# A change to a kernel

A Trainium2 kernel in raw Bass. Each change is traced through the code before it is run; then its result is given, and at the end why.

## The inputs

From the reference program:

~~~python
D_MODEL = 1024
BATCH = 1
SEQ = 256
DEPTH = 2
DEC_BATCH = 1
DEC_SEQ = 256
PAST_LEN = 128
HEAD_DIM = 64
N_Q_HEADS = 8
N_KV_HEADS = 2
Q_PER_KV = N_Q_HEADS // N_KV_HEADS
ATTN_WIDTH = N_Q_HEADS * HEAD_DIM
KV_WIDTH = N_KV_HEADS * HEAD_DIM
WINDOW = 128
ATTN_BLOCK = 128
KEY_SPAN = ATTN_BLOCK + 2 * WINDOW
ROPE_THETA = 10000.0
SSD_HEADS = 16
SSD_HEAD_DIM = 64
SSD_WIDTH = SSD_HEADS * SSD_HEAD_DIM
SSD_GROUPS = 2
SSD_HEADS_PER_GROUP = SSD_HEADS // SSD_GROUPS
SSD_STATE = 128
SSD_CONV = 5
SSD_CHUNK = 128
XBC_WIDTH = SSD_WIDTH + 2 * SSD_GROUPS * SSD_STATE
MIX_WIDTH = ATTN_WIDTH + SSD_WIDTH
IN_PROJ_WIDTH = ATTN_WIDTH + 2 * KV_WIDTH + SSD_WIDTH + XBC_WIDTH + 2 * SSD_HEADS
D_FF = 2816
FFN_CONV = 3
DEEPNORM_ALPHA = (2 * DEPTH) ** 0.25
DEEPNORM_BETA = (8 * DEPTH) ** -0.25
EPS = 1e-5
MASK_VALUE = -1e30
kernel_name = "hymba_style_bidir_ssd_swa_encoder"
_drawn_inputs = setup_inputs
def setup_inputs(seed: int = 0) -> dict:
    key = jax.random.key(seed)
    ks = jax.random.split(key, 24)
    f32 = jnp.float32
    nrm = lambda k, shape: jax.random.normal(k, shape, dtype=f32)
    dt0 = jnp.exp(jax.random.uniform(ks[9], (DEPTH, 2, SSD_HEADS), dtype=f32,
                                     minval=math.log(1e-3), maxval=math.log(1e-1)))
    return {
        "x_prompt": nrm(ks[0], (BATCH, SEQ, D_MODEL)),
        "x_sample": nrm(ks[1], (DEC_BATCH, DEC_SEQ, D_MODEL)),
        "ln_in_g": 1.0 + 0.02 * nrm(ks[2], (D_MODEL,)),
        "ln_in_b": 0.02 * nrm(ks[3], (D_MODEL,)),
        "w_in": nrm(ks[4], (DEPTH, D_MODEL, IN_PROJ_WIDTH)) * D_MODEL ** -0.5,
        "attn_sink": 0.5 * nrm(ks[5], (DEPTH, N_Q_HEADS)),
        "ssd_conv_w": nrm(ks[6], (DEPTH, SSD_CONV, XBC_WIDTH)) * SSD_CONV ** -0.5,
        "ssd_conv_b": 0.02 * nrm(ks[7], (DEPTH, XBC_WIDTH)),
        "ssd_a_log": jnp.log(jax.random.uniform(ks[8], (DEPTH, 2, SSD_HEADS), dtype=f32, minval=1.0, maxval=16.0)),
        "ssd_dt_bias": dt0 + jnp.log(-jnp.expm1(-dt0)),
        "ssd_d": 1.0 + 0.02 * nrm(ks[10], (DEPTH, SSD_HEADS)),
        "ssd_norm_g": 1.0 + 0.02 * nrm(ks[11], (DEPTH, SSD_WIDTH)),
        "w_out": nrm(ks[12], (DEPTH, MIX_WIDTH, D_MODEL)) * (MIX_WIDTH ** -0.5 * DEEPNORM_BETA),
        "ln1_g": 1.0 + 0.02 * nrm(ks[13], (DEPTH, D_MODEL)),
        "ln1_b": 0.02 * nrm(ks[14], (DEPTH, D_MODEL)),
        "w_up": nrm(ks[15], (DEPTH, D_MODEL, 2 * D_FF)) * D_MODEL ** -0.5,
        "ffn_conv_w": nrm(ks[16], (DEPTH, FFN_CONV, D_FF)) * FFN_CONV ** -0.5,
        "ffn_conv_b": 0.02 * nrm(ks[17], (DEPTH, D_FF)),
        "w_down": nrm(ks[18], (DEPTH, D_FF, D_MODEL)) * (D_FF ** -0.5 * DEEPNORM_BETA),
        "ln2_g": 1.0 + 0.02 * nrm(ks[19], (DEPTH, D_MODEL)),
        "ln2_b": 0.02 * nrm(ks[20], (DEPTH, D_MODEL)),
    }
def setup_inputs(seed=0):
    import zlib
    import numpy as np
    out = dict(_drawn_inputs(seed))
    spreads = {}
    factors = {'attn_sink': 8.0,
     'ssd_conv_b': 4.431,
     'ssd_d': 8.0,
     'ssd_norm_g': 6.741,
     'ffn_conv_b': 8.0}
    for name, (base, spread) in spreads.items():
        noise = np.random.default_rng([zlib.crc32(name.encode()), seed]).standard_normal(out[name].shape)
        drawn = base * np.exp(spread * noise) if base else spread * noise
        out[name] = __import__('jax').numpy.asarray(drawn.astype(out[name].dtype))
    for name, factor in factors.items():
        out[name] = (out[name] * factor).astype(out[name].dtype)
    return out
~~~

## The kernel

This version passes the check below. Parts that the changes do not touch are left out, as marked.

~~~python
from contextlib import ExitStack
import functools
import numpy as np
import concourse.bass as bass
from concourse import mybir
F32 = mybir.dt.float32
F32R = mybir.dt.float32r
ALU = mybir.AluOpType
ACT = mybir.ActivationFunctionType
AX_X = mybir.AxisListType.X
P = 128
DEPTH, D_MODEL, SEQ, NSEQ = 2, 1024, 256, 2
TOK = NSEQ * SEQ
BLK = 128
NBLK = TOK // BLK
HEAD = 64
QPK = 4
SSD_HEADS, SSD_WIDTH, STATE = 16, 1024, 128
HPG = 8
D_FF = 2816
CT = D_MODEL // P
FT = D_FF // P
ALPHA = (2 * DEPTH) ** 0.25
EPS = 1e-5
MASK = -1e30
SCALE = HEAD ** -0.5
U_DT = 0
U_K, U_V, U_Q = 1, 2, 3
U_CONV = 7
N_CONV = 12
U_Z = U_CONV + N_CONV
U_OUT = 27
N_OUT = 12
U_UP = U_OUT + N_OUT
U_DOWN = U_UP + 2 * FT
UNITS = U_DOWN + FT
RING = 5
AHEAD = RING - 1
BY_DMA = range(11, 31)
SILU_POOL = (1, 2, 3, 6, 7)
SQ = 32
LAST = 3
FINAL = 4
PM = {}
PF = {}
def _columns(table, widths):
    at = 0
    for name, w in widths:
        table[name] = (at, at + w)
        at += w
    return at
PM_W = _columns(PM, [("conv_w", N_CONV * 5), ("conv_b", N_CONV), ("norm_g", CT), ("sink", 8),
                     ("a_log", 32), ("dt_bias", 32), ("d_col", CT)])
PF_W = _columns(PF, [("conv_w", FT * 3), ("conv_b", FT), ("ln1_g", CT), ("ln1_b", CT),
                     ("ln2_g", CT), ("ln2_b", CT)])
CN = {}
CN_W = _columns(CN, [("ident", P), ("eps", 1), ("ln_g", CT), ("ln_b", CT), ("upper", P), ("lower", P), ("after", P),
                     ("before", P), ("cos", SEQ), ("sin", SEQ),
                     ("delta", HPG), ("neg_low", 1), ("is_a", 1), ("is_b", 1), ("a_of", 2), ("b_of", 2), ("cap_fwd", P), ("cap_bwd", P), ("fold", 32)])
PAIRS = [(g, t) for g in range(2) for t in range(NBLK)]
PRODS = [(i, kind) for i in range(len(PAIRS)) for kind in ("fwd", "bwd", "off")]
CN_HEAD = CN["upper"][0]
ATTN = [(t, m) for t in range(NBLK) for m in range(2)]
A0 = 8
AV_AT = {A0 + 6: 0, A0 + 9: 1}
AS_AT_RUN = 6
AHEAD_OF_RUN = 13 + AHEAD
AS_PAIR = 2
CB_AT = {12: (0, 1), 13: (2,), 15: (3,)}
TOP = float(np.finfo(np.float32).max)
def mixer_schedule():
    steps = []
    for n in range(U_OUT):
        i = n - A0
        if n in AV_AT:
            steps += [("AVP", AV_AT[n])] + [("AV", 4 * AV_AT[n] + a) for a in range(4)]
        steps += [("G", n), ("E", n)]
        if n == 2:
            steps += [("QH", 4)]
        if U_Q < n < U_Q + 5:
            steps += [("QH", n - U_Q - 1)]
        if n == 18:
            steps += [("SE", 0)]
        if U_Z <= n < U_OUT - 1:
            steps += [("SW", n - U_Z)]
        if i == AS_PAIR:
            steps += [("AS", i), ("AS", i + 1)]
        elif 0 <= i < 8 and i != AS_PAIR + 1:
            steps += [("AS", i)]
        if 0 <= i < 8:
            steps += [("AM", i)]
        if n - 1 - U_CONV in SILU_POOL:
            steps += [("SIL2", n - 1 - U_CONV)]
            if n - 1 - U_CONV >= 4:
                steps += [("XS", n - 1 - U_CONV)]
        if i == 8:
            steps += [("PT", 7), ("SIL2", n - 1 - U_CONV), ("XS", n - 1 - U_CONV)]
        j = n - 2 - U_CONV
        if n in CB_AT:
            steps += [("CB", c) for c in CB_AT[n]]
        if 4 <= j < N_CONV:
            steps += [("T", j)]
        if U_CONV < n < U_Z - 1:
# ... lines 104 to 196 left out
SCHED = mixer_schedule()
FIRST_BANK = 2
PAIR_BANK = (2, 0, 4, 6)
TP_BANKS = ((2, 3, 0, 1), (4, 5, 6, 7))
NORMS = 2 * DEPTH + 1
def unit_bank(n):
    return FIRST_BANK + n if n < 2 else n % 2
def trunk(nc, x_in, units, pm_d, pf_d, cn_d, gb_d, h_d, y_d):
    ctx = ExitStack()
    with ctx:
        def sb(name, shape, dt=F32):
            return ctx.enter_context(nc.sbuf_tensor(name, shape, dt))
        def sem(name):
            return ctx.enter_context(nc.semaphore(name))
        STEP = 2048
        sb("to_step", [P, -(-nc.sbuf_base // STEP) * STEP - nc.sbuf_base], mybir.dt.uint8)
        raw = sb("raw", [P, RING, 1024])
        wlo = nc.alloc_sbuf_tensor_at("wlo", [P, RING, 1024], F32R, offset=nc.sbuf_base - RING * 4096)
        whi = sb("whi", [P, RING, 1024], F32R)
        hhi = sb("hhi", [P, CT, TOK], F32R)
        hlo = sb("hlo", [P, CT, TOK], F32R)
        KB = 1024
        ARENA_KB = 106
# ... lines 220 to 226 left out
        st = sb("st", [P, NBLK, 4])
# ... lines 228 to 235 left out
        less_sink = sb("less_sink", [P, 2 * QPK])
        def at(name, kb, shape, dtype=F32, start=None):
            return nc.alloc_sbuf_tensor_at(name, shape, dtype, offset=(base if start is None else start) + int(kb * KB))
        hb = at("hb", 0, [P, NBLK, D_MODEL], start=base_h)
        ha = at("ha", 0, [P, NBLK, D_MODEL])
# ... lines 241 to 283 left out
        ps = ctx.enter_context(nc.psum_tensor("ps", [P, 8, 512], F32))
        def f(view):
            return view.bitcast(F32)
        def cst(name, lo=0, hi=None):
            a, b = CN[name]
            return cn[:, a + lo:(b if hi is None else a + hi)]
        def pmc(name, lo=0, hi=None):
            a, b = PM[name]
            return pm[:, a + lo:(b if hi is None else a + hi)]
# ... lines 293 to 313 left out
        xd_done, seg_full = sem("xd_done"), sem("seg_full")
        exp_done, w_sum, w_done, wo_done = sem("exp_done"), sem("w_sum"), sem("w_done"), sem("wo_done")
        own_full, capped = sem("own_full"), sem("capped")
        y_sum, gated = sem("y_sum"), sem("gated")
        as_const, as_full, as_max = sem("as_const"), sem("as_full"), sem("as_max")
        as_exp, as_den, as_norm = sem("as_exp"), sem("as_den"), sem("as_norm")
        pt_done, ah_done, al_done = sem("pt_done"), sem("ah_done"), sem("al_done")
        rms_sq, rms_pair, rms_mm, rms_std = sem("rms_sq"), sem("rms_pair"), sem("rms_mm"), sem("rms_std")
        rms_high, rms_low = sem("rms_high"), sem("rms_low")
        ssd_normed, sh_done, sl_done = sem("ssd_normed"), sem("sh_done"), sem("sl_done")
        acc_done, ln_sum, ln_mu, ln_var = sem("acc_done"), sem("ln_sum"), sem("ln_mu"), sem("ln_var")
        ln_std, ln_rstd, ln_normed = sem("ln_std"), sem("ln_rstd"), sem("ln_normed")
        ln_table, ln_half = sem("ln_table"), sem("ln_half")
        tp_full, fm_even, fm_odd, ln_hi = sem("tp_full"), sem("fm_even"), sem("fm_odd"), sem("ln_hi")
        h_spilled, h_loaded, gb_loaded, affined = sem("h_spilled"), sem("h_loaded"), sem("gb_loaded"), sem("affined")
        y_scaled, y_ready = sem("y_scaled"), sem("y_ready")
        low_minus = sem("low_minus")
        low_added = [sem(f"low_added{k}") for k in range(RING)]
        h_low, h_lows, entry_low = sem("h_low"), sem("h_lows"), sem("entry_low")
        entry_cols, entry_tp = sem("entry_cols"), sem("entry_tp")
        glu_center, glu_taps, glu_silu = sem("glu_center"), sem("glu_taps"), sem("glu_silu")
        glu_done, glu_hi, glu_ready = sem("glu_done"), sem("glu_hi"), sem("glu_ready")
        aux_use, aux_free, aux_counted = {}, [], {}
        def take(use, free, counted, key, releases, counts=True):
            use[key] = len(free)
            free.append(releases)
            if counts:
                counted[key] = len(counted) + 1
        n_t = 0
        for what, i in SCHED:
            aux = lambda key, rel, c=True: take(aux_use, aux_free, aux_counted, key, rel, c)
            if what == "DTT":
                aux(("DTT", 0), [(dtx_done, 1, 1)])
# ... lines 347 to 357 left out
            elif what == "AVP":
                aux(("AVP", i, "first"), [(al_done, 8, 4 * i + 4)], False)
                aux(("AVP", i), [(al_done, 8, 4 * i + 4)])
            elif what == "RS" and i == 0:
                aux(("RS", 0), [(rms_std, 1, 1)], False)
            elif what == "SD":
                aux(("SD", i), [(y_sum, 8, i + 1)])
        AUX_N = len(aux_counted)
        def aux_bank(key):
            return 6 + aux_use[key] % 2
        def wait_aux_free(eng, L, key):
            n = aux_use[key] - 2
            if n >= 0:
                for s, per, count in aux_free[n]:
                    eng.wait_ge(s, L * per + count)
        def wait_aux_full(eng, L, key):
            eng.wait_ge(aux_full, L * AUX_N + aux_counted[key])
        def unit(L, n):
            return L * UNITS + n
        def by_dma(m):
            return m < DEPTH * UNITS and m % UNITS in BY_DMA
        def splits(m):
            return sum(not by_dma(n) for n in range(m))
        def adds(m):
            return sum(by_dma(n) for n in range(m))
        def wait_split(eng, m):
            if by_dma(m):
                eng.wait_ge(low_added[m % RING], 16 * sum(by_dma(n) and n % RING == m % RING for n in range(m + 1)))
            else:
                eng.wait_ge(unit_split, splits(m + 1))
        def wait_high(eng, idx, s, j):
            eng.wait_ge(ln_hi, (idx * NSEQ + s) * 4 + j + 1)
        def wait_low(eng, idx, s, j):
            if idx == 0 and s == 0:
                eng.wait_ge(entry_low, j + 1)
            elif idx == 0:
                eng.wait_ge(h_low, j + 1)
            elif j < 2:
                eng.wait_ge(h_low, (idx * NSEQ + s) * 2 + j + 1)
            else:
                eng.wait_ge(h_lows, ((idx - 1) * NSEQ + s) * 2 + j - 1)
        def summed(idx, t):
            return idx * NBLK + max(idx - 1, 0) + t + 1 + (1 if idx and t == NBLK - 1 else 0)
        def transposed(s, c):
            return ps[:, TP_BANKS[s][c // 2], (c % 2) * SEQ:(c % 2 + 1) * SEQ]
        def pair_of(x, s, j):
            return x[:, 2 * j:2 * j + 2, token_cols(s)]
        def dt_raw(m):
            return raw[:, m % RING, 0:CT * 32].rearrange("p (c n) -> p c n", n=32)
        def dt_part(w, m, low):
            return w[:, m % RING, :].rearrange("p (c n) -> p c n", n=P)[:, :, 32 * low:32 * low + 32]
        def token_cols(s):
            return slice(s * SEQ, (s + 1) * SEQ)
        def query_key(x, k, i):
            return x[:, i, :] if i < QPK else k[:]
        def score_bank(i):
            return 4 if i == AS_PAIR + 1 else 2
        def valued(n):
            return ps[:, 4 + n % 4, 0:2 * QPK * SQ].rearrange("p (j t q) -> p j t q", j=QPK, q=SQ)
        def attended(x, n):
            b, a = divmod(n, 4)
            return x[:, 0:QPK, b * SEQ:(b + 1) * SEQ].rearrange("p j (t q) -> p j t q", t=2)[:, :, :, a * SQ:(a + 1) * SQ]
        def norm_columns(idx):
            if idx == 0:
                return cst("ln_g"), cst("ln_b")
            which = "ln1" if idx % 2 else "ln2"
            (g0, g1), (b0, b1) = PF[which + "_g"], PF[which + "_b"]
            return pf[:, g0:g1], pf[:, b0:b1]
        block = ctx.enter_context(nc.Block())
        @block.sync
        def _(sp_eng):
            def load(m):
                if m >= RING:
                    sp_eng.wait_ge(unit_used, m - RING + 1)
                if m % UNITS == U_DT:
                    sp_eng.dma_start(raw[:, m % RING, 0:CT * 32], units[m][:, 0:CT * 32]).then_inc(raw_loaded[m % RING], 16)
                else:
                    sp_eng.dma_start(raw[:, m % RING, :], units[m]).then_inc(raw_loaded[m % RING], 16)
            def load_gb(idx):
                sp_eng.dma_start(gb[:], gb_d[idx].unsqueeze(0).broadcast_to((P, 2, D_MODEL))).then_inc(gb_loaded, 16)
            for t in range(2):
                sp_eng.dma_start(hb[:, t, :], x_in[t]).then_inc(x_loaded[t], 16)
            sp_eng.dma_start(cn[:, 0:CN_HEAD], cn_d[:, 0:CN_HEAD]).then_inc(cn_head, 16)
            load(0)
            load(1)
            for t in range(2, NBLK):
                sp_eng.dma_start(hb[:, t, :], x_in[t]).then_inc(x_loaded[t], 16)
            load(2)
            sp_eng.dma_start(cn[:, CN_HEAD:CN_W], cn_d[:, CN_HEAD:CN_W]).then_inc(cn_loaded, 16)
            for m in range(3, RING):
                load(m)
            for L in range(DEPTH):
                for n in range(UNITS):
                    if n == U_OUT + RING:
# ... lines 452 to 455 left out
                        sp_eng.wait_ge(h_spilled, L * 16 + 16)
                        sp_eng.dma_start(ha[:], h_d).then_inc(h_loaded, 16)
                    if unit(L, n) >= RING:
                        load(unit(L, n))
                    if n == RING + 3:
                        sp_eng.wait_ge(ln_normed, L * 2 * NBLK + NBLK)
                        sp_eng.dma_start(h_d, hb[:]).then_inc(h_spilled, 16)
                    if n == U_CONV + RING:
                        sp_eng.wait_ge(v_done, L + 1)
# ... lines 465 to 469 left out
                    if n == U_DOWN + RING + 1:
                        wait_low(sp_eng, 2 * L + 1, 1, 1)
                        wait_low(sp_eng, 2 * L + 1, 1, 3)
                        load_gb(2 * L + 1)
            sp_eng.wait_ge(affined, (NORMS - 1) * 2 * NBLK)
            load_gb(NORMS - 1)
            for t in range(NBLK):
                for half in range(2):
                    cols = slice(half * 512, (half + 1) * 512)
                    sp_eng.wait_ge(y_ready, 2 * t + half + 1)
                    sp_eng.dma_start(y_d[t][:, cols], hb[:, t, cols]).then_inc(y_stored, 16)
            sp_eng.wait_ge(y_stored, NBLK * 2 * 16)
        @block.gpsimd
        def _(pool):
            def lows(idx):
                for s in range(NSEQ):
                    first = idx == 0 and s == 0
                    for j in () if idx == 0 and s else range(4) if first else (2, 3):
                        pool.wait_ge(ln_hi, (idx * NSEQ + s) * 4 + j + 1)
                        nc.gpsimd.tensor_tensor(pair_of(hlo, s, j), hfm[:, 2 * j:2 * j + 2, :], f(pair_of(hhi, s, j)),
                                                ALU.subtract).then_inc(entry_low if first else h_lows, 1)
            nc.gpsimd.memset(avg[:], 1.0 / D_MODEL).then_inc(avg_set, 1)
            for L in range(DEPTH):
                if L:
# ... lines 494 to 506 left out
                for what, i in SCHED:
                    if (what in ("S", "SH") and i != AHEAD_OF_RUN or what == "LA") and by_dma(unit(L, i - 1)):
                        m = unit(L, i - 1)
                        pool.wait_ge(low_minus, adds(m + 1))
                        pool.dma_start(wlo[:, m % RING, :], units[m], accum_op=ALU.add).then_inc(low_added[m % RING], 16)
                    elif what == "AN":
                        pool.wait_ge(as_den, L * 8 + i + 1)
# ... lines 514 to 547 left out
        def _(act):
            A = nc.scalar.activation
            def split(m):
                if m < DEPTH * UNITS:
                    act.wait_ge(raw_loaded[m % RING], (m // RING) * 16 + 16)
                    if m % UNITS == U_DT:
                        A(dt_part(whi, m, 0), dt_raw(m), ACT.Copy).then_inc(unit_hi, 1)
                    else:
                        A(whi[:, m % RING, :], raw[:, m % RING, :], ACT.Copy).then_inc(unit_hi, 1)
                    if by_dma(m):
                        act.wait_ge(unit_hi, m + 1)
                        A(wlo[:, m % RING, :], f(whi[:, m % RING, :]), ACT.Copy, scale=-1.0).then_inc(low_minus, 1)
            def squares(idx, t):
                act.wait_ge(ln_mu, (idx - 1) * NBLK + t + 1)
                A(junk[:], hb[:, t, :], ACT.Square, bias=st[:, t, 1:2], accum_out=st[:, t, 2:3]).then_inc(ln_var, 1)
                act.wait_ge(ln_var, (idx - 1) * NBLK + t + 1)
                A(st[:, t, 3:4], st[:, t, 2:3], ACT.Sqrt, scale=1.0 / D_MODEL, bias=cst("eps")).then_inc(ln_std, 1)
            def root_first(t):
                act.wait_ge(ln_sum, t + 1)
                A(st[:, t, 3:4], st[:, t, 2:3], ACT.Sqrt, bias=cst("eps")).then_inc(ln_std, 1)
            def wide(idx, s, j):
                gam, bet = norm_columns(idx)
# ... lines 570 to 573 left out
                if idx:
                    act.wait_ge(affined, idx * 2 * NBLK)
                if s:
                    wait_low(act, idx, 0, j)
# ... lines 578 to 580 left out
            def high(idx, s, j):
                if j % 2:
                    act.wait_ge(fm_odd, (idx * NSEQ + s) * 4 + j + 1)
                else:
                    act.wait_ge(fm_even, (idx * NSEQ + s) * 4 + j + 2)
                A(pair_of(hhi, s, j), hfm[:, 2 * j:2 * j + 2, :], ACT.Copy).then_inc(ln_hi, 1)
            def highs(idx, s):
                wide(idx, s, 1)
                high(idx, s, 0)
                high(idx, s, 1)
                high(idx, s, 2)
                wide(idx, s, 3)
                high(idx, s, 3)
# ... lines 594 to 607 left out
            def root_table():
                A(spare[:], cst("eps"), ACT.Sqrt).then_inc(ln_table, 1)
# ... lines 610 to 624 left out
            for L in range(DEPTH):
                act.wait_ge(pm_loaded, L * 16 + 16)
                for what, i in SCHED:
# ... lines 628 to 685 left out
                    elif what == "SM":
# ... lines 687 to 689 left out
                        for d in range(2):
                            rows = slice(d * 64, d * 64 + 64)
                            src = ps[rows, aux_bank(("AO", 0)), :].rearrange("p (a b s) -> p a b s", b=2, s=P)[:, :, d, :]
                            A(off_hi[rows, :, :], src, ACT.Copy).then_inc(off_high, 1)
                    elif what == "T":
                        wait_aux_full(act, L, ("T", i))
# ... lines 696 to 722 left out
                    elif what == "AX":
# ... lines 724 to 726 left out
                        for j in range(QPK):
                            A(sc[i % 2][:, j, :], ps[:, score_bank(i) + j // 2, (j % 2) * SEQ:(j % 2 + 1) * SEQ], ACT.Exp, scale=SCALE,
                              bias=ast[:, i % 2, 1, j:j + 1], accum_out=ast[:, i % 2, 3, j:j + 1])
                        A(ast[:, i % 2, 4, :], ast[:, i % 2, 2, :], ACT.Exp).then_inc(as_exp, 1)
                    elif what == "AV":
                        wait_aux_full(act, L, ("AVP", i // 4))
# ... lines 733 to 776 left out
        def _(pe):
            mm = nc.tensor.matmul
            def three(out, slot, cols, xhi, xlo, start, stop):
                mm(out, whi[:, slot, cols], xhi, start=start, stop=False)
                mm(out, whi[:, slot, cols], xlo, start=False, stop=False)
                return mm(out, wlo[:, slot, cols], xhi, start=False, stop=stop)
            def by_columns(slot, bank, between=None):
                for c in range(CT):
                    if between and c == CT // 2:
                        between()
                    last = three(ps[:, bank, :], slot, slice(c * P, (c + 1) * P), hhi[:, c, :], hlo[:, c, :],
                                 c == 0, c == CT - 1)
                last.then_inc(unit_used, 1)
            def in_reach(a):
                near = P // SQ
                both = [(kb, slice(0, 2)) for kb in range(a, near + a + 1)]
                first = [(kb, slice(0, 1)) for kb in range(a)]
                second = [(kb, slice(1, 2)) for kb in range(near + a + 1, 2 * near)]
                return both + first + second
            def values(L, b):
                pe.wait_ge(v_spread, (L + 1) * 256)
                pe.wait_ge(pt_done, L * 8 + 4 * b + 4)
                pe.wait_ge(as_exp, L * 8 + 4)
                wait_aux_free(pe, L, ("AVP", b, "first"))
                wait_aux_free(pe, L, ("AVP", b))
                if b:
                    pe.wait_ge(al_done, L * 8 + 4)
                rounds = [in_reach(a) for a in range(P // SQ)]
                for n in range(SEQ // SQ):
                    for a in range(P // SQ):
                        rows = slice(a * SQ, (a + 1) * SQ)
                        kb, seen = rounds[a][n]
                        for g in range(2):
                            last = mm(valued(a)[g * HEAD:(g + 1) * HEAD, :, seen, :],
                                      v_rep[rows, b * (SEQ // SQ) + kb, g * HEAD:(g + 1) * HEAD],
                                      p_t[rows, :, kb, 2 * g:2 * g + 2, seen, :],
                                      start=n == 0, stop=n == SEQ // SQ - 1, skip_group_check=True)
                last.then_inc(aux_full, 1)
            def scores(L, i):
                t, m = ATTN[i]
                if i < 2:
                    pe.wait_ge(qk_low, L * 5 + (5 if i else 3))
                if i and i != AS_PAIR + 1:
                    pe.wait_ge(as_exp, L * 8 + i)
                keys = token_cols(t // 2)
                for n in range(2):
                    for q, k in ((ahi, k_hi), (alo, k_hi), (ahi, k_lo)):
                        for g in range(2):
                            rows = slice(g * HEAD, (g + 1) * HEAD)
                            last = mm(ps[:, score_bank(i) + g, n * SEQ:(n + 1) * SEQ],
                                      q[rows, 2 * m + n, t * BLK:(t + 1) * BLK], k[rows, keys],
                                      start=q is ahi and k is k_hi, stop=k is k_lo, skip_group_check=True)
                last.then_inc(as_full, 1)
            def run(L, i):
                values(L, AV_AT[i])
                if i - A0 == AS_AT_RUN:
                    scores(L, i - A0)
            def keep_warm(n, bank):
                for _ in range(n):
                    mm(ps[:, bank, 0:P], avg[:], avg[:], start=True, stop=True)
            def part(idx, used, n, s, kind, tiles):
                slot, bank = (used + n) % RING, (FIRST_BANK, FIRST_BANK + 1, 0)[n]
                for c in tiles:
                    x = (hlo if kind == "hi lo" else hhi)[:, c, token_cols(s)]
                    w = (wlo if kind == "lo hi" else whi)[:, slot, c * P:(c + 1) * P]
                    out = ps[:, bank, token_cols(s)]
                    if n == 0 and idx % 2 == 0:
                        out, w = ps[0:64, bank, token_cols(s)], whi[:, slot, c * P:c * P + 64]
                    stop = c == CT - 1 and kind == ("hi lo" if n == 0 and idx % 2 == 0 else "lo hi")
                    last = mm(out, w, x, start=c == 0 and kind == "hi hi" and not (s and (idx or n == 2)), stop=stop,
                              skip_group_check=True)
                    if s and stop:
                        last.then_inc(unit_used, 1)
            def low_weights(used, n, tiles):
                slot, bank = (used + n) % RING, (FIRST_BANK, FIRST_BANK + 1, 0)[n]
                for c in tiles:
                    last = mm(ps[:, bank, :], wlo[:, slot, c * P:(c + 1) * P], hhi[:, c, :], start=False,
                              stop=c == CT - 1, skip_group_check=True)
                    if c == CT - 1:
                        last.then_inc(unit_used, 1)
# ... lines 857 to 915 left out
            def first_units(idx, used):
# ... lines 917 to 931 left out
                for n in range(2):
                    part(idx, used, n, 0, "hi lo", (4, 5))
                wait_low(pe, idx, 0, 3)
                for n in range(2):
                    for kind in ("hi hi", "hi lo"):
                        part(idx, used, n, 0, kind, (6, 7))
                transposes(idx, 2)
                transposes(idx, 3)
                wait_split(pe, used + 2)
                for kind in ("hi hi", "hi lo"):
                    part(idx, used, 2, 0, kind, range(CT))
                for kind, ready in (("hi hi", wait_high), ("hi lo", wait_low)):
                    for j in range(2):
                        ready(pe, idx, 1, j)
                        for n in range(2):
                            part(idx, used, n, 1, kind, (2 * j, 2 * j + 1))
                for n in split_units:
                    part(idx, used, n, 1, "lo hi", range(4))
                second_half(idx, used)
            def transposes(idx, t):
                s = t // 2
                pe.wait_ge(ln_normed, idx * NBLK + t + 1)
                pe.wait_ge(ln_sum, summed(idx, 2 * s + 1))
                for c in range(CT):
                    last = nc.tensor.transpose(transposed(s, c)[:, (t % 2) * BLK:(t % 2 + 1) * BLK],
                                               hb[:, t, c * P:(c + 1) * P], ident)
                last.then_inc(tp_full, 1)
            def three_rows(bank, slot, xhi, xlo, start, stop):
                t, half = divmod(bank, 2)
                rows, cols = slice(t * BLK, (t + 1) * BLK), slice(half * 512, (half + 1) * 512)
                mm(ps[:, bank, :], xhi[:, rows], whi[:, slot, cols], start=start, stop=False)
                mm(ps[:, bank, :], xlo[:, rows], whi[:, slot, cols], start=False, stop=False)
                return mm(ps[:, bank, :], xhi[:, rows], wlo[:, slot, cols], start=False, stop=stop)
            def by_rows(slot, xhi, xlo, start=False, before=None, banks=range(8), ends=True):
                for b in banks:
                    if before and b in before:
                        pe.wait_ge(*before[b])
                    last = three_rows(b, slot, xhi, xlo, start, False)
                if ends:
                    last.then_inc(unit_used, 1)
            def last_units(idx, units3):
                for t in range(NBLK):
                    if t == NBLK - 1:
                        transposes(idx, 0)
                        transposes(idx, 1)
                        for half in range(2):
                            for j, (slot, xhi, xlo) in enumerate(units3):
                                last = three_rows(2 * t + half, slot, xhi, xlo, False, j == LAST - 1)
                                if half:
                                    last.then_inc(unit_used, 1)
                            if half == 0:
                                last.then_inc(acc_done, 1)
                        continue
                    for j, (slot, xhi, xlo) in enumerate(units3):
                        for half in range(2):
                            last = three_rows(2 * t + half, slot, xhi, xlo, False, j == LAST - 1)
                    last.then_inc(acc_done, 1)
            def final_units(units4, used):
                for t in range(NBLK):
                    for half in range(2):
                        for j, (slot, xhi, xlo) in enumerate(units4):
                            if t == 0 and half == 0:
                                wait_split(pe, used + j)
                            last = three_rows(2 * t + half, slot, xhi, xlo, False, j == FINAL - 1)
                        if half or t == NBLK - 1:
                            last.then_inc(acc_done, 1)
            pe.wait_ge(avg_set, 1)
            keep_warm(18, 7)
            pe.wait_ge(cn_head, 16)
            for half in range(2):
                for t in range(2):
                    pe.wait_ge(ln_normed, 2 if t and half else 1)
                    if t and not half:
                        pe.wait_ge(entry_cols, 1)
                    for c in range(4 * half, 4 * half + 4):
                        last = nc.tensor.transpose(transposed(0, c)[:, t * BLK:(t + 1) * BLK], hb[:, t, c * P:(c + 1) * P], ident)
                    if half:
                        last.then_inc(tp_full, 1)
# ... lines 1010 to 1012 left out
            for L in range(DEPTH):
                for what, i in SCHED:
# ... lines 1015 to 1122 left out
                    elif what == "SB":
                        g, t = PAIRS[i]
                        if i == 0:
                            pe.wait_ge(as_const, 1)
                            pe.wait_ge(own_done, L * 2 + 2)
                            pe.wait_ge(as_exp, L * 8 + 8)
                            pe.wait_ge(al_done, L * 8 + 8)
                        else:
# ... lines 1131 to 1170 left out
                    elif what == "RS":
# ... lines 1172 to 1174 left out
                        pe.wait_ge(rms_low, L + 1)
                        mm(ps[:, aux_bank((what, i)), :], avg_r[:], rms_lo[:], start=False, stop=True).then_inc(rms_mm, 1)
                first_units(2 * L + 1, unit(L, U_UP))
                for k in range(1, FT):
# ... lines 1179 to 1205 left out
        def _(dve):
            V = nc.vector
            def split(m):
                if m < DEPTH * UNITS and not by_dma(m):
                    dve.wait_ge(unit_hi, m + 1)
                    if m % UNITS == U_DT:
                        V.tensor_tensor(dt_part(whi, m, 1), dt_raw(m), f(dt_part(whi, m, 0)),
                                        ALU.subtract).then_inc(unit_split, 1)
                        return
                    V.tensor_tensor(wlo[:, m % RING, :], raw[:, m % RING, :], f(whi[:, m % RING, :]),
                                    ALU.subtract).then_inc(unit_split, 1)
            def gain(idx, h, i):
                t, row = i % NBLK, i // NBLK
                if i == 0:
                    dve.wait_ge(gb_loaded, idx * 16 + 16)
                if row:
                    dve.wait_ge(affined, idx * 2 * NBLK + t + 1)
                V.tensor_tensor(h[:, t, :], h[:, t, :], gb[:, row, :], ALU.add if row else ALU.mult).then_inc(affined, 1)
            def sums(idx, t):
                dve.wait_ge(acc_done, (idx - 1) * NBLK + t + 1)
                dve.wait_ge(affined, (idx - 1) * 2 * NBLK + NBLK + t + 1)
                h = ha if idx % 2 else hb
                V.scalar_tensor_tensor(out=hb[:, t, :].rearrange("p (b n) -> p b n", b=2),
                                       in0=h[:, t, :].rearrange("p (b n) -> p b n", b=2), scalar=ALPHA,
                                       in1=ps[:, 2 * t:2 * t + 2, :], op0=ALU.mult, op1=ALU.add,
                                       accum_out=st[:, t, 0:1]).then_inc(ln_sum, 1)
                dve.wait_ge(ln_sum, summed(idx, t))
                V.tensor_scalar(st[:, t, 1:2], st[:, t, 0:1], -1.0 / D_MODEL, None, ALU.mult).then_inc(ln_mu, 1)
            def last_sums(idx, last_unit):
                t = NBLK - 1
                h = ha if idx % 2 else hb
                dve.wait_ge(affined, idx * 2 * NBLK)
                for half in range(2):
                    cols = slice(half * 512, (half + 1) * 512)
                    if half == 0 or idx == NORMS - 1:
                        dve.wait_ge(acc_done, (idx - 1) * NBLK + t + half + 1)
                    else:
                        dve.wait_ge(unit_used, last_unit)
                    V.scalar_tensor_tensor(out=hb[:, t, cols], in0=h[:, t, cols], scalar=ALPHA,
                                           in1=ps[:, 2 * t + half, :], op0=ALU.mult, op1=ALU.add,
                                           accum_out=st[:, t, 2 * half:2 * half + 1]).then_inc(ln_sum, 1)
                dve.wait_ge(ln_sum, summed(idx, t))
                V.tensor_scalar(st[:, t, 1:2], st[:, t, 0:1], st[:, t, 2:3], -1.0 / D_MODEL, ALU.add,
                                ALU.mult).then_inc(ln_mu, 1)
            def moments(t):
                for half in range(2):
                    dve.wait_ge(x_loaded[t], 16)
                    V.bn_stats(moms[:, t, half, :], hb[:, t, half * 512:(half + 1) * 512]).then_inc(ln_half, 1)
                dve.wait_ge(ln_half, 2 * t + 2)
                V.bn_aggr(st[:, t, 1:3], moms[:, t, :, :]).then_inc(ln_sum, 1)
            def normed_first(t):
                rstd(0, t)
                dve.wait_ge(ln_rstd, t + 1)
                if t == 1:
                    for half in range(2):
                        x = hb[:, t, half * 512:(half + 1) * 512]
                        V.tensor_scalar(x, x, st[:, t, 1:2], st[:, t, 3:4], ALU.subtract, ALU.mult).then_inc(
                            ln_normed if half else entry_cols, 1)
                else:
                    V.tensor_scalar(hb[:, t, :], hb[:, t, :], st[:, t, 1:2], st[:, t, 3:4], ALU.subtract,
                                    ALU.mult).then_inc(ln_normed, 1)
            def rstd(idx, t):
                dve.wait_ge(ln_std, idx * NBLK + t + 1)
                V.reciprocal(st[:, t, 3:4], st[:, t, 3:4]).then_inc(ln_rstd, 1)
            def normed(idx, t):
                rstd(idx, t)
                dve.wait_ge(ln_rstd, idx * NBLK + t + 1)
                V.tensor_scalar(hb[:, t, :], hb[:, t, :], st[:, t, 1:2], st[:, t, 3:4], ALU.add, ALU.mult).then_inc(ln_normed, 1)
            def affine(idx, s, j):
                gam, bet = norm_columns(idx)
# ... lines 1276 to 1279 left out
                if idx:
                    dve.wait_ge(affined, idx * 2 * NBLK)
                if s:
                    wait_low(dve, idx, 0, j)
# ... lines 1284 to 1286 left out
            def low(idx, s, j):
                dve.wait_ge(ln_hi, (idx * NSEQ + s) * 4 + j + 1)
                V.tensor_tensor(pair_of(hlo, s, j), hfm[:, 2 * j:2 * j + 2, :], f(pair_of(hhi, s, j)),
                                ALU.subtract).then_inc(h_low, 1)
# ... lines 1291 to 1332 left out
            def chain(ins):
                count[0] += 1
                ins.then_inc(link, 1)
                dve.wait_ge(link, count[0])
            for L in range(DEPTH):
                dve.wait_ge(pm_loaded, L * 16 + 16)
                chain(V.tensor_scalar(less_sink[:], pmc("sink"), -1.0, None, ALU.mult))
                for what, i in SCHED:
# ... lines 1341 to 1372 left out
                    elif what == "SX":
                        X, AB = sp[:, 0, :], sp[:, 1, :]
# ... lines 1375 to 1381 left out
                    elif what == "SP":
# ... lines 1383 to 1394 left out
                        chain(V.scalar_tensor_tensor(out=dt[:].rearrange("p t c -> p (t c)"), in0=PL, scalar=2.0,
                                                     in1=MX, op0=ALU.mult, op1=ALU.add))
                        V.tensor_scalar(U1, dt[:].rearrange("p t c -> p (t c)"), 1e-6, None, ALU.max).then_inc(dt_floor, 1)
                        sides = la_sides[:, 0:512].rearrange("p (m r s h) -> p m r s h", r=2, s=2, h=8)
                        chain(V.tensor_tensor(U2.rearrange("p (t c) -> p t c", c=32), dt[:],
                                              neg_a[:].unsqueeze(1).broadcast_to((P, NBLK, 32)), ALU.mult))
                        for side in range(2):
                            V.tensor_scalar(sides[:, :, :, side, :],
                                            U2.rearrange("p (m h) -> p m h", h=8).unsqueeze(2).broadcast_to((P, 16, 2, 8)),
                                            1.0 - 2 * side, None, ALU.mult).then_inc(la_done, 1)
                    elif what == "SP2":
                        X, E_ = sp[:, 0, :], sp[:, 2, :]
# ... lines 1407 to 1411 left out
                    elif what == "SM":
# ... lines 1413 to 1429 left out
                        for d in range(2):
                            rows = slice(d * 64, d * 64 + 64)
                            for g in range(2):
                                dst = off_w[rows, g, :, :].rearrange("p (a b) s -> p a b s", b=2)[:, :, d, :]
                                V.tensor_scalar(dst, f(off_z[rows, :, :]), cst("b_of", g, g + 1)[rows, :],
                                                cst("a_of", g, g + 1)[rows, :], ALU.mult, ALU.add).then_inc(off_done, 1)
                    elif what == "ROT":
                        n = (i + 1) % 5
# ... lines 1438 to 1496 left out
                        chain(V.scalar_tensor_tensor(out=other, in0=cst("after" if t % 2 else "before").unsqueeze(1).broadcast_to((P, QPK, P)),
                                                     scalar=MASK / SCALE, in1=other, op0=ALU.mult, op1=ALU.add))
# ... lines 1499 to 1501 left out
                    elif what == "AD":
                        dve.wait_ge(as_exp, L * 8 + i + 1)
                        if i >= 2:
                            dve.wait_ge(as_norm, 2 * (L * 8 + i - 1))
# ... lines 1506 to 1570 left out
                for n in range(U_DOWN, UNITS - LAST + 1):
                    if n < UNITS - LAST:
                        split(unit(L, n + AHEAD))
                    i = n - U_DOWN - 3
                    if i == 0:
                        dve.wait_ge(tp_full, (2 * L + 2) * NBLK)
                    if 0 <= i < 2 * NBLK:
                        gain(2 * L + 1, hb, i)
                if L < DEPTH - 1:
                    layer_norm(2 * L + 2, unit(L, UNITS))
                    continue
                dve.wait_ge(gb_loaded, NORMS * 16)
                idx = 2 * L + 2
                for t in range(NBLK):
                    if t < NBLK - 1:
                        sums(idx, t)
                    else:
                        last_sums(idx, None)
                    dve.wait_ge(ln_mu, (idx - 1) * NBLK + t + 1)
                    V.scalar_tensor_tensor(out=y1[:], in0=hb[:, t, :], scalar=st[:, t, 1:2], in1=gb[:, 0, :],
                                           op0=ALU.add, op1=ALU.mult).then_inc(y_scaled, 1)
                    rstd(idx, t)
                    dve.wait_ge(ln_rstd, idx * NBLK + t + 1)
                    dve.wait_ge(y_scaled, t + 1)
                    for half in range(2):
                        cols = slice(half * 512, (half + 1) * 512)
                        V.scalar_tensor_tensor(out=hb[:, t, cols], in0=y1[:, cols], scalar=st[:, t, 3:4], in1=gb[:, 1, cols],
                                               op0=ALU.mult, op1=ALU.add).then_inc(y_ready, 1)
def constants():
    k = np.arange(P)[:, None]
    q = np.arange(P)[None, :]
    freq = np.float32(10000.0) ** (-np.arange(0, HEAD, 2, dtype=np.float32) / np.float32(HEAD))
    ang = np.arange(SEQ, dtype=np.float32)[None, :] * freq[np.arange(P) % (HEAD // 2)][:, None]
    row = np.arange(P)
    sign = np.where(row % HEAD < HEAD // 2, np.float32(-1), np.float32(1))[:, None]
    is_a = (row // 8) % 2 == 1
    own = ((row // 4) % 2)[:, None] == np.arange(2)[None, :]
    return {
        "delta": (row // 32 % 2 * 4 + row % 4)[:, None] == np.arange(HPG)[None, :], "neg_low": np.where(row % 32 >= 16, -1.0, 0.0)[:, None],
        "is_a": is_a[:, None], "is_b": ~is_a[:, None], "a_of": own & is_a[:, None], "b_of": own & ~is_a[:, None],
        "cap_fwd": np.where(q >= k, np.float32(TOP), np.float32(MASK)),
        "cap_bwd": np.where(q <= k, np.float32(TOP), np.float32(MASK)), "ident": np.eye(P), "fold": (row % 32)[:, None] == np.arange(32)[None, :], "upper": q >= k, "lower": q <= k,
        "after": k > q, "before": k < q, "cos": np.cos(ang), "sin": sign * np.sin(ang),
        "eps": np.full((P, 1), EPS),
    }
def lay_out(x_prompt, x_sample, ln_in_g, ln_in_b, w_in, attn_sink, ssd_conv_w, ssd_conv_b, ssd_a_log,
            ssd_dt_bias, ssd_d, ssd_norm_g, w_out, ln1_g, ln1_b, w_up, ffn_conv_w, ffn_conv_b, w_down,
            ln2_g, ln2_b):
    def by_columns(w):
        n = w.shape[1] // P
        return w.reshape(CT, P, n, P).transpose(2, 1, 0, 3).reshape(n, P, D_MODEL)
    def channels(v):
        return v.reshape(-1, P).T
    def by_halves(v):
        return v.reshape(-1, 2, 2, 2, 4).transpose(0, 1, 3, 2, 4).reshape(-1, 32)
    def everywhere(v):
        return np.broadcast_to(v.reshape(1, -1), (P, v.size))
# ... lines 1628 to 1666 left out
def kernel(**inputs):
# ... lines 1668 to 1671 left out
    for name, a in lay_out(**{k: np.asarray(v) for k, v in inputs.items()}).items():
        a = np.ascontiguousarray(a)
        arrays[f"in_{name}"] = a
        args.append(nc.dram_tensor(f"in_{name}", a.shape, mybir.dt.from_np(a.dtype), kind="ExternalInput").ap())
    h_d = nc.dram_tensor("h_kept", (P, NBLK, D_MODEL), F32, kind="Internal").ap()
    y_d = nc.dram_tensor("out_y", (NBLK, P, D_MODEL), F32, kind="ExternalOutput").ap()
# ... lines 1678 to 1682 left out
~~~

## The check

Each version is built for the chip and then run in the instruction-level simulator with its race detector on. The run must end, and the outputs must be finite and agree with the reference within bounds. A version can fail by a data race, a semaphore race, a deadlock, NaN or inf, wrong values, a read of memory that it has not written, or a refusal by the build. The simulator fills memory that was never written with NaN and refuses most reads of bytes that still belong to an earlier tile.

## Change 1, to the kernel above

~~~diff
--- before.py
+++ after.py
@@ -326,7 +326,7 @@
         ln_table, ln_half = sem("ln_table"), sem("ln_half")
         tp_full, fm_even, fm_odd, ln_hi = sem("tp_full"), sem("fm_even"), sem("fm_odd"), sem("ln_hi")
         h_spilled, h_loaded, gb_loaded, affined = sem("h_spilled"), sem("h_loaded"), sem("gb_loaded"), sem("affined")
-        y_scaled, y_ready = sem("y_scaled"), sem("y_ready")
+        y_scaled, y_ready, sums_added = sem("y_scaled"), sem("y_ready"), sem("sums_added")
         low_minus = sem("low_minus")
         low_added = [sem(f"low_added{k}") for k in range(RING)]
         h_low, h_lows, entry_low = sem("h_low"), sem("h_lows"), sem("entry_low")
@@ -962,6 +962,12 @@
                 mm(ps[:, bank, :], xhi[:, rows], whi[:, slot, cols], start=start, stop=False)
                 mm(ps[:, bank, :], xlo[:, rows], whi[:, slot, cols], start=False, stop=False)
                 return mm(ps[:, bank, :], xhi[:, rows], wlo[:, slot, cols], start=False, stop=stop)
+            def quarter_rows(t, at0, slot, xhi, xlo, stop):
+                out, w = ps[:, 2 * t + 1, at0 - 512:at0 - 256], slice(at0, at0 + 256)
+                rows = slice(t * BLK, (t + 1) * BLK)
+                mm(out, xhi[:, rows], whi[:, slot, w], start=False, stop=False, skip_group_check=True)
+                mm(out, xlo[:, rows], whi[:, slot, w], start=False, stop=False, skip_group_check=True)
+                return mm(out, xhi[:, rows], wlo[:, slot, w], start=False, stop=stop, skip_group_check=True)
             def by_rows(slot, xhi, xlo, start=False, before=None, banks=range(8), ends=True):
                 for b in banks:
                     if before and b in before:
@@ -989,6 +995,13 @@
             def final_units(units4, used):
                 for t in range(NBLK):
                     for half in range(2):
+                        if t == NBLK - 1 and half:
+                            for quarter in range(2):
+                                at0 = 512 + quarter * 256
+                                for j, (slot, xhi, xlo) in enumerate(units4):
+                                    last = quarter_rows(t, at0, slot, xhi, xlo, j == FINAL - 1)
+                                last.then_inc(acc_done, 1)
+                            continue
                         for j, (slot, xhi, xlo) in enumerate(units4):
                             if t == 0 and half == 0:
                                 wait_split(pe, used + j)
@@ -1246,6 +1259,23 @@
                                            accum_out=st[:, t, 2 * half:2 * half + 1]).then_inc(ln_sum, 1)
                 dve.wait_ge(ln_sum, summed(idx, t))
                 V.tensor_scalar(st[:, t, 1:2], st[:, t, 0:1], st[:, t, 2:3], -1.0 / D_MODEL, ALU.add,
+                                ALU.mult).then_inc(ln_mu, 1)
+            def end_sums(idx):
+                t = NBLK - 1
+                h = ha if idx % 2 else hb
+                dve.wait_ge(affined, idx * 2 * NBLK)
+                for part, (at0, width, col) in enumerate(((0, 512, 0), (512, 256, 2), (768, 256, 3))):
+                    cols = slice(at0, at0 + width)
+                    dve.wait_ge(acc_done, (idx - 1) * NBLK + t + part + 1)
+                    V.scalar_tensor_tensor(out=hb[:, t, cols], in0=h[:, t, cols], scalar=ALPHA,
+                                           in1=ps[:, 2 * t + at0 // 512, at0 % 512:at0 % 512 + width], op0=ALU.mult,
+                                           op1=ALU.add, accum_out=st[:, t, col:col + 1]).then_inc(ln_sum, 1)
+                    if part == 1:
+                        dve.wait_ge(ln_sum, summed(idx, t))
+                        V.tensor_tensor(st[:, t, 0:1], st[:, t, 0:1], st[:, t, 2:3], ALU.add).then_inc(sums_added, 1)
+                dve.wait_ge(sums_added, 1)
+                dve.wait_ge(ln_sum, summed(idx, t) + 1)
+                V.tensor_scalar(st[:, t, 1:2], st[:, t, 0:1], st[:, t, 3:4], -1.0 / D_MODEL, ALU.add,
                                 ALU.mult).then_inc(ln_mu, 1)
             def moments(t):
                 for half in range(2):
@@ -1585,7 +1615,7 @@
                     if t < NBLK - 1:
                         sums(idx, t)
                     else:
-                        last_sums(idx, None)
+                        end_sums(idx)
                     dve.wait_ge(ln_mu, (idx - 1) * NBLK + t + 1)
                     V.scalar_tensor_tensor(out=y1[:], in0=hb[:, t, :], scalar=st[:, t, 1:2], in1=gb[:, 0, :],
                                            op0=ALU.add, op1=ALU.mult).then_inc(y_scaled, 1)
~~~

### Trace

1. The diff, hunk by hunk.
 - Semaphores: `sums_added` is added beside `y_scaled`, `y_ready`.
 - PE: `quarter_rows(t, at0, ...)` writes `ps[:, 2*t+1, at0-512:at0-256]` with three matmuls of 256 columns.
 - PE: `final_units` replaces t=3, half=1 (bank 7) by two quarters, each ending in an `acc_done` increment.
 - DVE: `end_sums(idx)` takes three parts of tile 3, columns 0:512, 512:768, 768:1024, sums into `st[:, 3, 0]`, `2`, `3`; one `tensor_tensor` adds column 2 into column 0; then the mean goes into column 1.
 - DVE: the final loop calls `end_sums(idx)` in place of `last_sums(idx, None)`.

2. Semaphore budget. One name is added. The Trainium skill (overview) gives 256 semaphores per NeuronCore, of which some are reserved. The printed names plus five `low_added` and the families such as `raw_loaded` and `x_loaded` come to roughly 120 to 150; some declarations are in the left-out lines 293 to 313. One more is unlikely to matter, though the total cannot be formed.

3. `quarter_rows` indices. For t=3: quarter 0 has at0=512, out = `ps[:, 7, 0:256]`, w = columns 512:768 of the slot; quarter 1 has at0=768, out = `ps[:, 7, 256:512]`, w = 768:1024. The old form for bank 7, half=1 used `cols = slice(512, 1024)` onto the full bank. The same columns land in the same places. The output is 256 fp32 within one 2 KiB bank. Operands are F32R on both sides, as before, with a moving width of 256.

4. Do the accumulation bits survive? All calls use start=False, so no bits are cleared. Bank 7 was started by an earlier `by_rows(... start=...)` over the whole bank, and its written bits are set on all 512 columns, so each quarter adds. Quarter 0 ends with stop=True while quarter 1 continues; the skill's PSUM page says `last_mm` has no observable effect on hardware. In a simulator group check, a stop on part of a group followed by start=False elsewhere could be questioned, but every one of these calls carries `skip_group_check=True`. The kernel's `low_weights` and `part` use the same flag on sub-bank column ranges: `part` with s=0 and then s=1 accumulates in `token_cols(s)` halves of 256 with start=False. Closed by the flag.

5. PE order of weights. `wait_split(pe, used + j)` runs only at t=0, half=0, so all four slots are ready before t=3. No `unit_used` increment is in `final_units`, and none is removed. The `continue` skips only the old half body.

6. Count of `acc_done`. Take idx=4 at the end, so (idx-1)*NBLK = 12. Increments by `final_units`: t=0,1,2 one each, giving 13, 14, 15, provided earlier norms gave 12. Each `last_units` gives t=0,1,2 one each, and t=3 one at half 0: four per norm, three norms, 12. Then t=3 half 0 (`t == NBLK - 1`) gives 16, quarter 0 gives 17, quarter 1 gives 18. `end_sums` waits 12+3+part+1 = 16, 17, 18. These match. All increments come from the in-order PE, whose matmuls complete in program order by the TensorE page.

7. PSUM bank collision. Can DVE read bank 7 while PE writes it? Part 1 waits for `acc_done` 17, which quarter 0's last matmul raises. PE's next instructions are quarter 1's matmuls onto `ps[:, 7, 256:512]`, with no wait between: in `final_units` the quarter loop goes straight from `last.then_inc(acc_done, 1)` to the next j loop. Quarter 1 has 12 matmuls of 256 columns. DVE part 1 reads `ps[:, 7, 0:256]` on all 128 partitions as soon as 17 arrives. So PE writes and DVE reads touch the same bank and the same four quadrants with disjoint columns and nothing ordering them. The PSUM page states this case outright: a different address in the same bank × quadrant still collides, and the rule is to guard by bank × quadrant, not by address. In the old code half 0 was bank 6 and half 1 bank 7, so DVE read bank 6 while PE wrote bank 7, which is safe.

8. Could timing put the read after quarter 1? DVE part 0 waits for 16, then reads 512 columns at 1× on 0.96 GHz, over 600 ns. From 16 PE does quarter 0 then quarter 1: 24 matmuls of 256 columns, about 110 ns each at the best clock rate for one pass, more if fp32r takes more; about 2.6 µs. Quarter 0 ends near 1.3 µs, DVE is by then idle at its wait, and quarter 1 runs for another 1.3 µs. Part 1's read falls squarely inside it. Even without the overlap nothing orders the pair. Does any passing code pair a read and a write in one bank without order? `transposes` and `wide` work on TP_BANKS: `transposed(s, c)` puts c=2j and 2j+1 in bank j, and reads of bank j wait on `tp_full` or, for the first ones at the entry, on `entry_tp`; the printed `scores` waits on `as_exp` before rewriting its bank. No printed line shows a concurrent same-bank pair, so none grants leave.

9. DVE sums. `summed(4, 3)` = 16+3+3+1+1 = 24. Increments of `ln_sum`: first norm 4; three norms of 5 give 19; the final t=0..2 give 22; part 0 gives 23, part 1 gives 24, part 2 gives 25. The wait at part==1 for 24 covers both columns 0 and 2. The mean waits for 25 and `sums_added` 1, which has one increment in the kernel. `affined` is waited for at 32, the value reached by the last gain. All hold.

10. Column 3 of `st[:, 3]`. Part 2 writes the sum to it; the mean reads it as a scalar; ACT's `squares` then writes columns 2 and 3 after `ln_mu`. The `ln_mu` wait of 16 orders these. The in-place add on column 0 has both SBUF inputs on the same partitions. Column 2 was last written by `squares(4, 3)` of an earlier norm, long done. The scalar operand and dtype follow the old line's form. Closed by `act.wait_ge(ln_mu, ...)`.

11. Weighing. Arithmetic, counts and the deadlock question all come out sound. One fault remains: PE writes columns 256:512 of bank 7 while DVE reads columns 0:256 of the same bank on the same partitions, unordered between `acc_done` 17 and 18. It is met on any plausible schedule. The forecast is a PSUM bank conflict, reported as a data race; the remaining doubt is whether the race detector looks at banks or only at bytes.

Verdict before the run: it fails with a data race (chance of passing: 12 in 100).

### Result

The version failed with a data race.

~~~text
PsumBankConflict: PSUM bank conflict (core 0): DVE READ(ps) and the earlier PE WRITE(ps) both use PSUM bank 7, partitions 0-31, and nothing orders them: the earlier instruction is PE instruction #6358 and engine DVE is only synchronized with PE instructions through #6346.
Prior Instruction I-9673 :  PE Matmult out=[dt.float32@ps_set+3840:[[4096, 128], [1, 256]]] in=[dt.float32r@wlo_49_set+4864:[[5120, 128], [1, 256]], dt.float32r@uhi_104_set+11136:[[11264, 128], [1, 128]]] start_tensor_calc=False stop_tensor_calc=True tile_size=(128, 128) tile_position=(0, 0)  update:S[acc_done]++1
Current Instruction I-11932 : DVE TensorScalarPtr wait:S[acc_done]>=17 out=[dt.float32@hb_50_set+3584:[[4096, 128], [1, 256]], dt.float32@st_set+14:[[16, 128], [1, 1]]] in=[dt.float32@hb_50_set+3584:[[4096, 128], [1, 256]], 1.4142135623730951, dt.float32@ps_set+3584:[[4096, 128], [1, 256]]] op0=AluOpType.mult reverse0=False op1=AluOpType.add reverse1=False apply_transpose=False is_tensor_scalar_addr=False is_scalar_tensor_tensor=True is_tensor_tensor_scan=False negate_second_output=False  update:S[ln_sum]++1
~~~

## Trying a fix

Step 7 found this. `PE instruction #6358` is quarter 1's last matmul, at ps+3840, columns 256:512 of bank 7; the DVE read at ps+3584, columns 0:256, waits for `S[acc_done]>=17`, which covers PE only through #6346. PE's later writes need another bank, ordered after its reader.

~~~diff
--- before.py
+++ after.py
@@ -963,8 +963,8 @@
                 mm(ps[:, bank, :], xlo[:, rows], whi[:, slot, cols], start=False, stop=False)
                 return mm(ps[:, bank, :], xhi[:, rows], wlo[:, slot, cols], start=False, stop=stop)
-            def quarter_rows(t, at0, slot, xhi, xlo, stop):
-                out, w = ps[:, 2 * t + 1, at0 - 512:at0 - 256], slice(at0, at0 + 256)
+            def quarter_rows(t, at0, bank, slot, xhi, xlo, start, stop):
+                out, w = ps[:, bank, at0 - 512:at0 - 256], slice(at0, at0 + 256)
                 rows = slice(t * BLK, (t + 1) * BLK)
-                mm(out, xhi[:, rows], whi[:, slot, w], start=False, stop=False, skip_group_check=True)
+                mm(out, xhi[:, rows], whi[:, slot, w], start=start, stop=False, skip_group_check=True)
                 mm(out, xlo[:, rows], whi[:, slot, w], start=False, stop=False, skip_group_check=True)
                 return mm(out, xhi[:, rows], wlo[:, slot, w], start=False, stop=stop, skip_group_check=True)
@@ -997,9 +997,13 @@
                     for half in range(2):
                         if t == NBLK - 1 and half:
-                            for quarter in range(2):
-                                at0 = 512 + quarter * 256
-                                for j, (slot, xhi, xlo) in enumerate(units4):
-                                    last = quarter_rows(t, at0, slot, xhi, xlo, j == FINAL - 1)
-                                last.then_inc(acc_done, 1)
+                            slot, xhi, xlo = units4[0]
+                            quarter_rows(t, 768, 2 * t + 1, slot, xhi, xlo, False, True)
+                            for j, (slot, xhi, xlo) in enumerate(units4):
+                                last = quarter_rows(t, 512, 2 * t + 1, slot, xhi, xlo, False, j == FINAL - 1)
+                            last.then_inc(acc_done, 1)
+                            pe.wait_ge(ln_sum, summed(NORMS - 1, 0))
+                            for j, (slot, xhi, xlo) in enumerate(units4[1:]):
+                                last = quarter_rows(t, 768, 0, slot, xhi, xlo, j == 0, j == FINAL - 2)
+                            last.then_inc(acc_done, 1)
                             continue
                         for j, (slot, xhi, xlo) in enumerate(units4):
@@ -1265,5 +1269,5 @@
                 h = ha if idx % 2 else hb
                 dve.wait_ge(affined, idx * 2 * NBLK)
-                for part, (at0, width, col) in enumerate(((0, 512, 0), (512, 256, 2), (768, 256, 3))):
+                for part, (at0, width, col) in enumerate(((0, 512, 0), (512, 256, 2))):
                     cols = slice(at0, at0 + width)
                     dve.wait_ge(acc_done, (idx - 1) * NBLK + t + part + 1)
@@ -1271,8 +1275,14 @@
                                            in1=ps[:, 2 * t + at0 // 512, at0 % 512:at0 % 512 + width], op0=ALU.mult,
                                            op1=ALU.add, accum_out=st[:, t, col:col + 1]).then_inc(ln_sum, 1)
-                    if part == 1:
-                        dve.wait_ge(ln_sum, summed(idx, t))
-                        V.tensor_tensor(st[:, t, 0:1], st[:, t, 0:1], st[:, t, 2:3], ALU.add).then_inc(sums_added, 1)
-                dve.wait_ge(sums_added, 1)
+                cols = slice(768, 1024)
+                V.scalar_tensor_tensor(out=hb[:, t, cols], in0=h[:, t, cols], scalar=ALPHA,
+                                       in1=ps[:, 2 * t + 1, 256:512], op0=ALU.mult, op1=ALU.add).then_inc(sums_added, 1)
+                dve.wait_ge(ln_sum, summed(idx, t))
+                V.tensor_tensor(st[:, t, 0:1], st[:, t, 0:1], st[:, t, 2:3], ALU.add).then_inc(sums_added, 1)
+                dve.wait_ge(sums_added, 2)
+                dve.wait_ge(acc_done, (idx - 1) * NBLK + t + 3)
+                V.scalar_tensor_tensor(out=hb[:, t, cols], in0=hb[:, t, cols], scalar=1.0,
+                                       in1=ps[:, 0, 256:512], op0=ALU.mult, op1=ALU.add,
+                                       accum_out=st[:, t, 3:4]).then_inc(ln_sum, 1)
                 dve.wait_ge(ln_sum, summed(idx, t) + 1)
                 V.tensor_scalar(st[:, t, 1:2], st[:, t, 0:1], st[:, t, 3:4], -1.0 / D_MODEL, ALU.add,
~~~

All PE writes to bank 7 now precede `acc_done` 17. The last three units of quarter 1 go to bank 0, after `ln_sum` 20 shows that tile 0 was read, and DVE adds them after 18. `acc_done` still ends at 18, `ln_sum` at 25; `sums_added` reaches 2. The risks are a left-out user of bank 0, the form of `units4`, and the partial stops. They look small, because bank 0 has no other printed use there. Chance of passing: 87 in 100.

The patched version stopped with an error in the simulator.

~~~text
RuntimeError: Attempt to read from psum tensor ps but that data is in the middle of an accumulation group. 
~~~

### A second try, on top of the first

The bank conflict is gone, and the run shows a fault that it hid; the first patch fell short there. The message names no bank or instruction. Unflagged `three_rows` calls in `by_rows` likely open bank 7 over 512 columns with `stop=False`. Since change 1, its only stops come from `quarter_rows`, on 256 columns with `skip_group_check=True`. Flagged matmuls most likely leave the simulator's group record alone, so the record stays open when DVE reads bank 7. The flagged groups in `scores` and `values` are opened and closed by flagged calls, so they do not contradict this. Bank 0's old group was closed unflagged at tile 0. A repair can close bank 7 with an unflagged stop over all 512 columns before DVE reads. Unit 0 can do so at full width; units 1 to 3 then add the quarters.

~~~diff
--- before.py
+++ after.py
@@ -998,7 +998,7 @@
                         if t == NBLK - 1 and half:
                             slot, xhi, xlo = units4[0]
-                            quarter_rows(t, 768, 2 * t + 1, slot, xhi, xlo, False, True)
-                            for j, (slot, xhi, xlo) in enumerate(units4):
-                                last = quarter_rows(t, 512, 2 * t + 1, slot, xhi, xlo, False, j == FINAL - 1)
+                            three_rows(2 * t + 1, slot, xhi, xlo, False, True)
+                            for j, (slot, xhi, xlo) in enumerate(units4[1:]):
+                                last = quarter_rows(t, 512, 2 * t + 1, slot, xhi, xlo, False, j == FINAL - 2)
                             last.then_inc(acc_done, 1)
                             pe.wait_ge(ln_sum, summed(NORMS - 1, 0))
~~~

Unit 0 now closes bank 7's group in the form that the passing kernel used. Units 1 to 3 add to columns 0:256 there and make columns 256:512 in bank 0, so each product is still added once. The counts stay 17, 18 and 25, and all bank 7 writes precede 17. The doubt is how the simulator records a flagged matmul on a closed group, which the message does not tell; a different record per bank would fail again. Chance of passing: 80 in 100.

The patched version passed the check.

The run bears out that bank 7 needed more than flagged, 256-column stops; whether width or flag decided is untested. Not run on a chip. The first patch cured the conflict, and the second keeps that: the early read stays, but unit 0 of quarter 1 precedes 17, and the rest goes to bank 0 after `ln_sum` 20. The second patch answers the simulator's group rule alone. The first try's "need another bank" is too strict: writes to bank 7 that wait for DVE's read would be ordered too. "its only stops come from `quarter_rows`" holds for the last norm alone: `last_units` stops bank 7 unflagged. The `by_rows` opening is a guess at left-out calls.

## Why change 1 failed

Two engines' accesses to PSUM have to be ordered by bank and quadrant, not by address; this is the rule of the skill's PSUM page. Before the change, the part read early was bank 6 and PE's next writes went to bank 7, which was read only after its last matmul.

The runs showed a second rule, the simulator's own: it refuses a read of PSUM data in the middle of an accumulation group. The old code closed bank 7 with an unflagged stop over all 512 columns. Change 1 left only 256-column stops with `skip_group_check=True`. One such stop on each quarter did not let the first try pass; an unflagged stop at full width did.

A chip could be harmed by the bank conflict too, where the two accesses overlap in time: the page measured TensorE writes against VectorE reads at disjoint columns of one bank, giving `PSUM_COLLISION` and wrong read data. Not run here. The page lets hardware read a partial sum in mid-group if the read is synchronised.

The trace in hindsight. The forecast was right, and step 7 decided it. Step 11's "One fault remains" is too sure: once the conflict was gone, the first try met the accumulation group error. Step 4 raised a doubt about the group check on the matmuls alone and ended it with "Closed by the flag"; it did not ask whether the group is still open when DVE reads bank 7, which is what the first try met: the patched version passed after an unflagged full-width stop was put in. Step 4 is false in "`low_weights` and `part` use the same flag on sub-bank column ranges": `low_weights` writes the whole bank, `ps[:, bank, :]`; and `part` starts with start=True at s=0, not "with start=False". Step 8's "in bank j" should be `TP_BANKS[s][j]`, bank 2 for s=0, j=0. Its "DVE is by then idle at its wait" and "falls squarely inside it" are not shown: they leave out the work that DVE still has for tile 2 before `end_sums`. The fault needs only the missing order, not that timing. Step 10's "`squares(4, 3)` of an earlier norm" should be `squares(3, 3)`, since 4 is the final idx. Step 2's total is a guess. Steps 4 (who starts bank 7), 6, 8 and 9 lean on left-out lines for starts, calls, `wide` and earlier counts. The result settles the closing doubt: for these two engines' accesses to PSUM the detector looks at the bank, not only at bytes.

To carry over. When a change splits one PSUM bank's accumulation into column pieces so that another engine can read the first piece early, check whether TensorE still writes the rest of that bank in the same quadrants after the signal with no wait for the reader, and whether the group opened over the whole bank is still closed in the form that the simulator accepts.
